# A change to a kernel

A Trainium2 kernel in Tile. Each change is traced through the code before it is run; then its result is given, and at the end why.

## The reference

~~~python
import math
import jax, jax.numpy as jnp
from jax import lax
import numpy as np
D_MODEL = 1024
BATCH = 1
SEQ = 1024
DEPTH = 1
CHUNK = 64
Q_BLOCK = 128
SB_HEADS = 8
SB_HEAD_DIM = 64
SB_WIDTH = SB_HEADS * SB_HEAD_DIM
DA_HEADS = 4
DA_HEAD_DIM = 64
DA_V_DIM = 2 * DA_HEAD_DIM
DA_QK_WIDTH = DA_HEADS * 2 * DA_HEAD_DIM
DA_V_WIDTH = DA_HEADS * DA_V_DIM
D_FF = 2816
N_SUB = 3
EPS = 1e-6
NEG = -1e30
IN_SIZES = (SB_WIDTH, SB_WIDTH, SB_WIDTH, DA_QK_WIDTH, DA_QK_WIDTH, DA_V_WIDTH, D_MODEL, D_MODEL)
IN_WIDTH = sum(IN_SIZES)
IN_SPLITS = tuple(int(v) for v in np.cumsum(IN_SIZES)[:-1])
kernel_name = "hybrid_stickbreak_diffattn_macaron_block"
def rms_norm(x, g):
    x32 = x.astype(jnp.float32)
    y = x32 * lax.rsqrt(jnp.mean(x32 * x32, axis=-1, keepdims=True) + EPS)
    return (y * g.astype(jnp.float32)).astype(x.dtype)
def swiglu(u, w_gate, w_up, w_down):
    return (jax.nn.silu(u @ w_gate) * (u @ w_up)) @ w_down
def to_blocks(t):
    b, h, s, d = t.shape
    return t.reshape(b, h, s // Q_BLOCK, Q_BLOCK, d).transpose(2, 0, 1, 3, 4)
def from_blocks(t):
    nb, b, h, qb, d = t.shape
    return t.transpose(1, 2, 0, 3, 4).reshape(b, h, nb * qb, d)
def stick_breaking_attention(q, k, v):
    s_len = q.shape[2]
    scale = 1.0 / math.sqrt(q.shape[-1])
    spos = jnp.arange(s_len)
    tpos = spos.reshape(s_len // Q_BLOCK, Q_BLOCK)
    def block(args):
        qi, ti = args
        z = jnp.einsum('bhqd,bhkd->bhqk', qi, k).astype(jnp.float32) * scale
        before = spos[None, :] < ti[:, None]
        log_fail = jnp.where(before, jax.nn.log_sigmoid(-z), 0.0)
        later = lax.cumsum(log_fail, axis=3, reverse=True) - log_fail
        w = jnp.where(before, jnp.exp(jax.nn.log_sigmoid(z) + later), 0.0)
        return jnp.einsum('bhqk,bhkd->bhqd', w.astype(v.dtype), v)
    return from_blocks(lax.map(block, (to_blocks(q), tpos)))
def differential_attention(q1, q2, k1, k2, v, lam):
    s_len = q1.shape[2]
    n_heads = q1.shape[1]
    scale = 1.0 / math.sqrt(q1.shape[-1])
    slopes = jnp.asarray(2.0 ** (-8.0 * (np.arange(n_heads) + 1) / n_heads), dtype=jnp.float32)
    spos = jnp.arange(s_len)
    tpos = spos.reshape(s_len // Q_BLOCK, Q_BLOCK)
    def block(args):
        qi1, qi2, ti = args
        allowed = (spos[None, :] // CHUNK) <= (ti[:, None] // CHUNK)
        dist = jnp.abs(ti[:, None] - spos[None, :]).astype(jnp.float32)
        bias = -slopes[:, None, None] * dist
        s1 = jnp.einsum('bhqd,bhkd->bhqk', qi1, k1).astype(jnp.float32) * scale + bias
        s2 = jnp.einsum('bhqd,bhkd->bhqk', qi2, k2).astype(jnp.float32) * scale + bias
        p = (jax.nn.softmax(jnp.where(allowed, s1, NEG), axis=-1)
             - lam * jax.nn.softmax(jnp.where(allowed, s2, NEG), axis=-1))
        return jnp.einsum('bhqk,bhkd->bhqd', p.astype(v.dtype), v)
    return from_blocks(lax.map(block, (to_blocks(q1), to_blocks(q2), tpos)))
def token_mixer(u, w_in, lq1, lk1, lq2, lk2, subln, w_branch_sb, w_branch_da, w_out, lambda_init):
    b, s, _ = u.shape
    proj = u @ w_in
    qa, ka, va, qd, kd, vd, ga, gd = jnp.split(proj, IN_SPLITS, axis=-1)
    def heads(t, h):
        return t.reshape(b, s, h, -1).transpose(0, 2, 1, 3)
    ya = stick_breaking_attention(heads(qa, SB_HEADS), heads(ka, SB_HEADS), heads(va, SB_HEADS))
    ya = ya.transpose(0, 2, 1, 3).reshape(b, s, SB_WIDTH)
    qd = qd.reshape(b, s, DA_HEADS, 2, DA_HEAD_DIM).transpose(0, 2, 3, 1, 4)
    kd = kd.reshape(b, s, DA_HEADS, 2, DA_HEAD_DIM).transpose(0, 2, 3, 1, 4)
    f32 = jnp.float32
    lam = (jnp.exp(jnp.sum(lq1.astype(f32) * lk1.astype(f32)))
           - jnp.exp(jnp.sum(lq2.astype(f32) * lk2.astype(f32))) + lambda_init)
    yd = differential_attention(qd[:, :, 0], qd[:, :, 1], kd[:, :, 0], kd[:, :, 1],
                                heads(vd, DA_HEADS), lam)
    yd = rms_norm(yd, subln) * (1.0 - lambda_init)
    yd = yd.transpose(0, 2, 1, 3).reshape(b, s, DA_V_WIDTH)
    merged = jax.nn.sigmoid(ga) * (ya @ w_branch_sb) + jax.nn.sigmoid(gd) * (yd @ w_branch_da)
    return merged @ w_out
def setup_inputs(seed: int = 0) -> dict:
    key = jax.random.key(seed)
    ks = jax.random.split(key, 24)
    f32 = jnp.float32
    def dense(k, shape, fan_in):
        return jax.random.normal(k, shape, f32) * fan_in ** -0.5
    L, D, F = DEPTH, D_MODEL, D_FF
    return {
        "x": jax.random.normal(ks[0], (BATCH, SEQ, D), f32),
        "c": jax.random.normal(ks[1], (BATCH, D), f32),
        "w_ada": dense(ks[2], (L, D, N_SUB * 3 * D), D),
        "b_ada": 0.01 * jax.random.normal(ks[3], (L, N_SUB * 3 * D), f32),
        "norm_pre": 1.0 + 0.05 * jax.random.normal(ks[4], (L, N_SUB, D), f32),
        "norm_post": 1.0 + 0.05 * jax.random.normal(ks[5], (L, N_SUB, D), f32),
        "ffn1_w_gate": dense(ks[6], (L, D, F), D),
        "ffn1_w_up": dense(ks[7], (L, D, F), D),
        "ffn1_w_down": dense(ks[8], (L, F, D), F),
        "w_in": dense(ks[9], (L, D, IN_WIDTH), D),
        "da_lambda_q1": 0.1 * jax.random.normal(ks[10], (L, DA_HEAD_DIM), f32),
        "da_lambda_k1": 0.1 * jax.random.normal(ks[11], (L, DA_HEAD_DIM), f32),
        "da_lambda_q2": 0.1 * jax.random.normal(ks[12], (L, DA_HEAD_DIM), f32),
        "da_lambda_k2": 0.1 * jax.random.normal(ks[13], (L, DA_HEAD_DIM), f32),
        "da_subln": 1.0 + 0.05 * jax.random.normal(ks[14], (L, DA_V_DIM), f32),
        "w_branch_sb": dense(ks[15], (L, SB_WIDTH, D), SB_WIDTH),
        "w_branch_da": dense(ks[16], (L, DA_V_WIDTH, D), DA_V_WIDTH),
        "w_out": dense(ks[17], (L, D, D), D),
        "ffn2_w_gate": dense(ks[18], (L, D, F), D),
        "ffn2_w_up": dense(ks[19], (L, D, F), D),
        "ffn2_w_down": dense(ks[20], (L, F, D), F),
    }
def reference(x, c, w_ada, b_ada, norm_pre, norm_post, ffn1_w_gate, ffn1_w_up, ffn1_w_down,
              w_in, da_lambda_q1, da_lambda_k1, da_lambda_q2, da_lambda_k2, da_subln,
              w_branch_sb, w_branch_da, w_out, ffn2_w_gate, ffn2_w_up, ffn2_w_down):
    b = x.shape[0]
    h = x
    for l in range(DEPTH):
        lambda_init = 0.8 - 0.6 * math.exp(-0.3 * l)
        mod = (jax.nn.silu(c) @ w_ada[l] + b_ada[l]).reshape(b, N_SUB, 3, D_MODEL)
        def sublayer(h, i, fn, resid_w):
            shift = mod[:, i, 0, None, :]
            scale = mod[:, i, 1, None, :]
            gate = mod[:, i, 2, None, :]
            u = rms_norm(h, norm_pre[l, i]) * (1.0 + scale) + shift
            return h + resid_w * gate * rms_norm(fn(u), norm_post[l, i])
        h = sublayer(h, 0, lambda u: swiglu(u, ffn1_w_gate[l], ffn1_w_up[l], ffn1_w_down[l]), 0.5)
        h = sublayer(h, 1, lambda u: token_mixer(u, w_in[l], da_lambda_q1[l], da_lambda_k1[l],
                                                 da_lambda_q2[l], da_lambda_k2[l], da_subln[l],
                                                 w_branch_sb[l], w_branch_da[l], w_out[l],
                                                 lambda_init), 1.0)
        h = sublayer(h, 2, lambda u: swiglu(u, ffn2_w_gate[l], ffn2_w_up[l], ffn2_w_down[l]), 0.5)
    return h
_drawn_inputs = setup_inputs
def setup_inputs(seed=0):
    import zlib
    import numpy as np
    out = dict(_drawn_inputs(seed))
    spreads = {}
    factors = {'b_ada': 3.752,
     'da_lambda_q1': 198.08,
     'da_subln': 3.326,
     'da_lambda_q2': 40.2,
     'da_lambda_k2': 8.0}
    for name, (base, spread) in spreads.items():
        noise = np.random.default_rng([zlib.crc32(name.encode()), seed]).standard_normal(out[name].shape)
        drawn = base * np.exp(spread * noise) if base else spread * noise
        out[name] = __import__('jax').numpy.asarray(drawn.astype(out[name].dtype))
    for name, factor in factors.items():
        out[name] = (out[name] * factor).astype(out[name].dtype)
    return out
~~~

## The kernel

This version passes the check below. Parts that the changes do not touch are left out, as marked.

~~~python
import math
from contextlib import ExitStack
import numpy as np
import concourse.bacc as bacc
import concourse.bass as bass
import concourse.tile as tile
from concourse import mybir
from concourse.bass_utils import run_bass_kernel_spmd
from concourse.masks import make_identity
F32 = mybir.dt.float32
F32R = mybir.dt.float32r
BF16 = mybir.dt.bfloat16
AF = mybir.ActivationFunctionType
ALU = mybir.AluOpType
PSUM = bass.MemoryType.PSUM
DRAM = bass.MemoryType.DRAM
P = 128
D = 1024
S = 1024
NK = D // P
NT = S // P
HALF = 512
DFF = 2816
NFF = DFF // P
EPS = 1e-6
NEG = -1e30
DA_HEADS = 4
HD = 64
LAMBDA_INIT = 0.8 - 0.6 * math.exp(-0.3 * 0)
NPAIR = NFF // 2
ROWS = 4
QT = 13
NFIRST = 3
STEPS = ((6, 8, 10), (0, 3, 6, 9), (1, 3, 5, 7), (2, 6, 9), (2, 5, 8), (4, 6, 8))
STG = 6
SB = 6
EXP_LN_TABLE = 6
SCALE = 1.0 / math.sqrt(HD)
def build(ctx, tc, A, out):
    nc = tc.nc
    V, ACT, PE, POOL, SP = nc.vector, nc.scalar, nc.tensor, nc.gpsimd, nc.sync
    const = ctx.enter_context(tc.tile_pool(name="const", bufs=1))
    dram = ctx.enter_context(tc.tile_pool(name="dram", bufs=1, space=DRAM))
    upool = ctx.enter_context(tc.tile_pool(name="upool", bufs=1))
    wpool = ctx.enter_context(tc.tile_pool(name="wpool", bufs=1))
    extra = {}
# ... lines 47 to 54 stand in the diff
    eps, lnb, warm = (few[:, n:n + 1] for n in range(3))
    V.memset(eps, EPS)
    V.memset(lnb, -32.0 * math.log(2.0))
    h_dram = [dram.tile([NT, P, D], F32, name=f"h_dram{i}") for i in range(2)]
    def bank_bufs(tag):
        return {"bufs": 6} if tag == "pa" else {}
    c_dram = dram.tile([1, D], F32, name="c_dram")
    def mod_sum(w, c, col, add, scale=1.0):
        return V.tensor_tensor_reduce(out=w, in0=w, in1=c, scale=scale, scalar=add, op0=ALU.mult, op1=ALU.add, accum_out=col)
    def mod_col(mp, j, c, add, scale=None):
        t = const.tile([P, NK], F32, name=f"modcol{j}")
        for k in range(NK):
            w = mp.tile([P, D], F32, name="wada", tag="row", bufs=ROWS - 1)
            SP.dma_start(w, A["wada"][j * NK + k])
            mod_sum(w, c, t[:, k:k + 1], add[:, k:k + 1], 1.0 if scale is None else scale[:, k:k + 1])
            yield
        return t
    def pre_cols(i):
        return badaT[:, (3 * i + 1) * NK:(3 * i + 2) * NK], npreT[:, i * NK:(i + 1) * NK]
    def post_cols(i):
        return badaT[:, (3 * i + 2) * NK:(3 * i + 3) * NK], npostT[:, i * NK:(i + 1) * NK]
    def prepare_pre(i):
        add, scale = pre_cols(i)
        return V.scalar_tensor_tensor(add, add, 1.0, scale, ALU.add, ALU.mult)
    def prepare_cols():
        for i in range(3):
            if i > 0:
                prepare_pre(i)
            add, scale = post_cols(i)
            V.tensor_scalar_mul(scale, scale, 1.0 if i == 1 else 0.5)
            V.tensor_mul(add, add, scale)
    def silu_c(mp):
        c = mp.tile([P, D], F32, name="csil", tag="csil")
        SP.dma_start(c, c_dram.broadcast_to([P, D]))
        return c
    def mods(mp, i, c):
        b = yield from mod_col(mp, 3 * i, c, badaT[:, 3 * i * NK:(3 * i + 1) * NK])
        a = yield from mod_col(mp, 3 * i + 1, c, *pre_cols(i))
        ab[i] = a, b
    def mod_gate(mp, i, c):
        g = yield from mod_col(mp, 3 * i + 2, c, *post_cols(i))
        row = dram.tile([1, D], F32, name=f"g_dram{i}")
        SP.dma_start(row.rearrange("o (k p) -> p (o k)", p=P), g)
        gates[i] = row.broadcast_to([P, D])
    ab, gates = {}, {}
    after = []
    started = []
    made = []
    def split(src, pool=None, tag="ws", bufs=4, eng=V):
        raw = wpool.tile([P, D], F32, name="raw", tag="raw", bufs=2)
        SP.dma_start(raw, src)
        h = (pool or wpool).tile([P, D], F32R, name="wsH", tag=tag + "H", bufs=bufs)
        l = (pool or wpool).tile([P, D], F32R, name="wsL", tag=tag + "L", bufs=bufs)
        made[:] = ACT.copy(h, raw).ins, eng.tensor_sub(l, raw, h.bitcast(F32)).ins
        return h, l
    def rstd_of(src, parts=1):
        junk = mpool.tile([P, D + 64], BF16, name="junk", tag="junk", bufs=1)
        ss = mpool.tile([P, 2], F32, name="ss", tag="ss", bufs=4)
        w = D // parts
        for n in range(parts):
            ACT.activation(junk[:, n * w:(n + 1) * w], src[:, n * w:(n + 1) * w], AF.Square, scale=1.0 / 32.0, accum_out=ss[:, n:n + 1])
        if parts == 2:
            V.tensor_add(ss[:, 0:1], ss[:, 0:1], ss[:, 1:2])
        sq = mpool.tile([P, 1], F32, name="sq", tag="sq", bufs=4)
        ACT.activation(sq, ss[:, 0:1], AF.Sqrt, bias=eps)
        r = mpool.tile([P, 1], F32, name="rs", tag="rs", bufs=4)
        V.reciprocal(r, sq)
# ... lines 122 to 132 left out
    def modulate(mp, ps, k, half, ab, mtag="u32", bufs=3, eng=V):
        a, b = ab
        u32 = mp.tile([P, HALF], F32, name="u32", tag=mtag, bufs=bufs)
        ACT.activation(u32, ps, AF.Identity, bias=b[:, k:k + 1], scale=a[:, k:k + 1])
# ... lines 137 to 140 left out
    def transposed(psum, hn, k, half, tag):
        ps = psum.tile([P, HALF], F32, name="tps", tag=tag, **bank_bufs(tag))
        for q in range(4):
            PE.transpose(ps[:, q * P:(q + 1) * P], hn[4 * half + q][:, k * P:(k + 1) * P], ident)
        return ps
    def transpose_half(mp, psum, hn, half, ab, ks=range(NK), tag="gu", **kw):
# ... lines 147 to 149 left out
    def mm3(ps, pairs):
        n = len(pairs)
        for i, ((aH, aL), (bH, bL)) in enumerate(pairs):
            PE.matmul(ps, aH, bH, start=i == 0, stop=False)
            PE.matmul(ps, aH, bL, start=False, stop=False)
            PE.matmul(ps, aL, bH, start=False, stop=i == n - 1)
# ... lines 156 to 158 left out
    def rstds(pool, srcs):
        n = len(srcs)
        ss = pool.tile([P, 4], F32, name="ss4", tag="ss4", bufs=2)
        for j, src in enumerate(srcs):
            junk = mpool.tile([P, D + 64], BF16, name="junk", tag="junk", bufs=1)
            ACT.activation(junk[:, :D], src, AF.Square, scale=1.0 / 32.0, accum_out=ss[:, j:j + 1])
            yield
        sq = pool.tile([P, 4], F32, name="sq4", tag="sq4", bufs=2)
        ACT.activation(sq[:, :n], ss[:, :n], AF.Sqrt, bias=eps)
        r = pool.tile([P, 4], F32, name="rs4", tag="rs4", bufs=2)
        V.reciprocal(r[:, :n], sq[:, :n])
        return r
    def post_norm_tile(y, g, res, dst, parts=1, tail=False):
        r = rstd_of(y, parts)
        cuts = [slice(0, HALF), slice(HALF, D)] if tail else [slice(0, D)]
        for c in cuts:
            V.scalar_tensor_tensor(y[:, c], y[:, c], r, g[:, c], ALU.mult, ALU.mult)
        for c in cuts:
            V.tensor_add(y[:, c], y[:, c], res[:, c])
            SP.dma_start(dst[:, c], y[:, c])
    def halves(pool, src, tag, bufs, w=HALF, eng=V):
# ... lines 180 to 183 left out
        ACT.copy(h, src)
# ... lines 185 to 188 left out
    def half1_blocks(pools, fp, psum, hn, abi, tag, taken=None):
# ... lines 190 to 197 left out
        def tile(n):
            return fp.tile([P, HALF], F32, name=n, tag="q", bufs=QT)
        def put(n, j, t):
            h, l = TB[n]
            h, l = h[j], l[j]
            ACT.copy(h, t)
            V.tensor_sub(l, t, h.bitcast(F32))
        def block(n, k, half, scale, bias, tag):
            t = tile(n)
            ACT.activation(t, transposed(psum, hn, k, half, tag), AF.Identity, bias=bias, scale=scale)
            return t
        b22, t2, early = [], [], set()
        for j in range(4):
            t1 = block("t1", j, 0, a[:, j:j + 1], 0.0, "pa")
            b22.append(block("b22", j + 4, 1, a[:, j + 4:j + 5], b[:, j + 4:j + 5], tag))
            t2.append(tile("t2"))
# ... lines 214 to 216 left out
            if j in kept:
                V.tensor_sub(t2[j], kept.pop(j), t2[j])
                early.add(j)
# ... lines 220 to 239 left out
    def product(ps, w, bs, first, blocks=range(4)):
        H, L = w
        for k in blocks:
            ks = slice(k * P, (k + 1) * P)
            bH, bL = bs(k)
            PE.matmul(ps, H[:, ks], bH, start=first and k == 0, stop=False, skip_group_check=not first)
            PE.matmul(ps, H[:, ks], bL, start=False, stop=False, skip_group_check=not first)
            PE.matmul(ps, L[:, ks], bH, start=False, stop=k == 3, skip_group_check=not first)
    class Matrix:
# ... lines 249 to 254 left out
        def raw_halves(self, src, raw, **kw):
            if raw is None:
                raw = wpool.tile([P, 2, HALF], F32, name="raw", tag="raw", bufs=2)
                SP.dma_start(raw, src)
            self.r1 = raw
            return halves(wpool, raw.rearrange("p a b -> p (a b)"), "ws", 4, D, **kw)
        def sums(self, late, again, tag="s"):
            r1 = self.r1
            if again:
                pool, t = (wpool, "raw") if tag == "s" else (late, "r0")
                r1 = pool.tile([P, 2, HALF], F32, name="raw", tag=t, bufs=2)
                SP.dma_start(r1, self.src[:, 0:2])
            r2 = self.r2 = self.fp.tile([P, 2, HALF], F32, name="raw2", tag="raw2", bufs=2)
            SP.dma_start(r2, self.src[:, 2:4])
# ... lines 269 to 274 left out
            for j, n in ((1, "S1"), (0, "S2")):
                h, l = H[:, j * HALF:(j + 1) * HALF], L[:, j * HALF:(j + 1) * HALF]
                ACT.copy(h, s21[:, j])
# ... lines 278 to 315 left out
        def copy11(self):
            self.c11 = self.q()
            return ACT.copy(self.c11, self.bank)
# ... lines 319 to 328 left out
        def p6(self):
            product(self.bank, self.w["S2"], block_of("T2"), False)
            self.c12 = self.q()
            ACT.copy(self.c12, self.bank)
        def p5(self):
# ... lines 334 to 336 left out
            self.copied = ACT.copy(self.c22, self.b)
# ... lines 338 to 362 left out
    def rest_first(late, ms, done):
        for i, m in enumerate(ms[:2]):
# ... lines 365 to 367 left out
            if i:
                ms[2].sums(late, True)
            m.p3()
            m.p7()
        for m in ms[:2]:
            m.p4()
        ms[2].sums34()
        ms[2].last()
        for i in range(2, len(ms)):
            m, nxt = ms[i], ms[i + 1] if i + 1 < len(ms) else None
# ... lines 378 to 390 left out
        done(len(ms) - 1)
# ... lines 392 to 404 left out
    def store_queue(c):
        return POOL if c == NPAIR - 1 else SP
# ... lines 407 to 410 left out
    def down_sums(fp, late, src, c, hd):
        r1 = wpool.tile([P, 2, HALF], F32, name="raw", tag="raw", bufs=2)
        SP.dma_start(r1, src[:, 0:2])
        r2 = fp.tile([P, 2, HALF], F32, name="raw2", tag="raw2", bufs=2)
        SP.dma_start(r2, src[:, 2:4])
# ... lines 416 to 423 left out
    def ffn(wg, wu, wd, start, pending, steps_fn, per_pair, steps2_fn, i, res_src, dst):
        hd = {}
        with tc.tile_pool(name="ffa", bufs=1, side="left", reuse_waits="tile") as fp, \
                tc.tile_pool(name="ffa_ps", bufs=1, space=PSUM, reuse_waits="tile") as psum:
# ... lines 428 to 434 left out
            with tc.tile_pool(name="fft", bufs=1, side="left", reuse_waits="tile") as tp, ExitStack() as more:
# ... lines 436 to 441 left out
                with tc.tile_pool(name="ffs", bufs=1, side="left", reuse_waits="tile") as sp:
# ... lines 443 to 446 left out
                pools.append(more.enter_context(tc.tile_pool(name="fft2", bufs=1, side="left", reuse_waits="tile")))
# ... lines 448 to 454 left out
                with tc.tile_pool(name="late", bufs=1, side="right", reuse_waits="tile") as late:
# ... lines 456 to 482 left out
        with tc.tile_pool(name="ffb0", bufs=1, side="left", reuse_waits="tile") as np_, \
                tc.tile_pool(name="ffb", bufs=1, side="left", reuse_waits="tile") as fp, \
                tc.tile_pool(name="nrm", bufs=1, side="left", reuse_waits="tile") as nrm, \
                tc.tile_pool(name="ffb_ps", bufs=4, space=PSUM, reuse_waits="tile") as psum:
# ... lines 487 to 495 left out
            def raw(n, c, cols=slice(0, HALF)):
                t = fp.tile([P, HALF], F32, name="stg", tag="stg", bufs=STG)[:, cols]
                loads.append(SP.dma_start(t, (A[wd][c][:, B[n]] if n in B else hd[n, c])[:, cols]))
                return t
            def mm(ps, s, t, ts, first, last, check, part=(0, 1, 2)):
                (sH, sL), (tH, tL) = s, t
                for n, (a, b) in enumerate(((sH, tH), (sH, tL), (sL, tH))):
                    if n in part:
                        PE.matmul(ps, a[:, ts], b, start=first and n == 0, stop=last and n == 2, skip_group_check=not check)
            copies = []
            y = [y_tile(t) for t in range(NT)]
            d0, d1 = slice(0, HALF), slice(HALF, D)
            banks = {}
            def finish(t):
                res = np_.tile([P, D], F32, name="res", tag="res", bufs=res_bufs)
                SP.dma_start(res, res_src(t))
# ... lines 512 to 515 left out
            def finish_all(ts):
                res, late = {}, []
                def load_res(t):
                    res[t] = np_.tile([P, D], F32, name="res", tag="res", bufs=res_bufs)
                    SP.dma_start(res[t], res_src(t))
                def moved():
                    with tc.issue_after(loads[-1].ins):
                        while late:
                            late.pop(0)()
# ... lines 525 to 528 left out
                for j, t in enumerate(ts):
                    V.scalar_tensor_tensor(y[t], y[t], r[:, j:j + 1], grow, ALU.mult, ALU.mult)
                    V.tensor_add(y[t], y[t], res[t])
                    moved()
                    late.append(lambda t=t: SP.dma_start(dst(t), y[t]))
                    if j + 2 < len(ts):
                        late.append(lambda t=ts[j + 2]: load_res(t))
# ... lines 536 to 546 left out
            for p, (sn, tn, bk) in enumerate((("A11", "B11", "A"), ("A12", "B21", "B"), ("S2", "T2", "A"), ("S1", "T1", "B"),
# ... lines 548 to 550 left out
                if p == 2:
                    SP.dma_start(grow, gates[i])
# ... lines 553 to 555 left out
                if p < 6:
                    for c in range(NPAIR):
# ... lines 558 to 567 left out
                        def block(c, s, t, ms=range(4), **kw):
                            for m in ms:
                                mm(bank[m], s, t, slice(m * P, (m + 1) * P), fresh and c == 0, c == NPAIR - 1, fresh, **kw)
                        if p == 0 and c < STG // 2:
                            block(c, s, t, part=(0,))
                            held.append((c, s, t))
# ... lines 574 to 576 left out
                        elif p == 5 and c >= NPAIR - 3:
                            block(c, s, t, (0, 1))
                            held.append((c, s, t))
# ... lines 580 to 584 left out
                else:
# ... lines 586 to 589 left out
                    for h in range(2):
                        for c in range(NPAIR):
# ... lines 592 to 597 left out
                            with ExitStack() as ahead:
# ... lines 599 to 601 left out
                                r = raw(sn, c, slice(h * 256, (h + 1) * 256))
                                s = halves(fp, r, "sb", SB, 256)
                                if h == 0:
                                    ts.append(halves(fp, raw(tn, c), "tb", NPAIR))
                            for m in range(2):
                                mm(bank[2 * h + m], s, ts[c], slice(m * P, (m + 1) * P), False, c == NPAIR - 1, False)
                            if h == 1:
                                next(turned, None)
                        for m in (2 * h, 2 * h + 1):
                            ACT.copy(y[4 + m][:, d0], bank[m])
# ... lines 612 to 621 left out
                for m in range(4):
                    if p == 0:
                        ACT.copy(y[m][:, d0], bank[m])
                    elif p == 1:
                        V.tensor_add(y[m][:, d0], bank[m], y[m][:, d0])
                    elif p == 2:
                        ACT.copy(y[m][:, d1], bank[m])
                    elif p == 3:
                        copies.append((V.tensor_copy if m % 2 else ACT.copy)(y[4 + m][:, d1], bank[m]).ins)
# ... lines 631 to 634 left out
                    elif p == 5:
                        copies.append(V.tensor_add(y[4 + m][:, d1], bank[m], y[4 + m][:, d1]).ins)
# ... lines 637 to 650 left out
    def load_x(t):
        xt.append(y_tile(t))
        SP.dma_start(xt[t], A["x"][t * P:(t + 1) * P, :])
    def start0(fp, psum, mats):
        with tc.tile_pool(name="ff0", bufs=1, side="left", reuse_waits="tile") as sp:
            start0_(sp, fp, psum, mats)
    def start0_(sp, fp, psum, mats):
        ccol = sp.tile([P, NK], F32, name="ccol", tag="ccol")
        SP.dma_start(ccol, A["ccol"])
# ... lines 660 to 662 left out
        SP.dma_start(colsT, A["colsT"])
# ... lines 664 to 677 left out
        for h in range(2):
            ps = psum.tile([P, HALF], F32, name="cps", tag="pa", bufs=6)
            for k in range(4):
                PE.matmul(ps[:, k * P:(k + 1) * P], ccol[:, 4 * h + k:4 * h + k + 1].broadcast_to([P, P]), ident, start=True, stop=True)
            spread.append((c[:, h * HALF:(h + 1) * HALF], ps))
        acol = const.tile([P, NK], F32, name="acol0")
        bcol = const.tile([P, NK], F32, name="bcol0")
        ab[0] = acol, bcol
        rows, raws = {}, {}
        def load_row(j):
            rows[j] = sp.tile([P, D], F32, name="w0", tag="row", bufs=10)
            SP.dma_start(rows[j], A["wada"][j])
        def load_raw(i):
            raws[i] = sp.tile([P, 2, HALF], F32, name="raw0", tag="raw0", bufs=4)
            SP.dma_start(raws[i], mats[i].src[:, 0:2])
# ... lines 693 to 701 left out
        def scale(k):
            add, mul = pre_cols(0)
            return on_v(mod_sum, rows[NK + k], c, acol[:, k:k + 1], add[:, k:k + 1], mul[:, k:k + 1])
        ss = sp.tile([P, NT], F32, name="ss8", tag="ss8")
        sq = sp.tile([P, NT], F32, name="sq8", tag="sq8")
        rs = sp.tile([P, NT], F32, name="rs8", tag="rs8")
        def square(t):
            junk = mpool.tile([P, D + 64], BF16, name="junk", tag="junk", bufs=1)
            on_a(ACT.activation, junk[:, :D], xt[t], AF.Square, scale=1.0 / 32.0, accum_out=ss[:, t:t + 1])
        def root(t0, t1):
            on_a(ACT.activation, sq[:, t0:t1], ss[:, t0:t1], AF.Sqrt, bias=eps)
        def inverse(t0, t1):
            on_v(V.reciprocal, rs[:, t0:t1], sq[:, t0:t1])
# ... lines 715 to 719 left out
        def weights(m, raw):
# ... lines 721 to 724 left out
            on_a(ACT.copy, H, flat)
# ... lines 726 to 744 left out
        scale(0)
        ps = transposed(psum, xt, 0, 0, "y")
        for k in range(NK):
            pool, tag, bufs = (sp, "u32", 3) if k < 4 else (fp, "q", QT)
            u32 = pool.tile([P, HALF], F32, name="u32", tag=tag, bufs=bufs)
            on_a(ACT.activation, u32, ps, AF.Identity, bias=bcol[:, k:k + 1], scale=acol[:, k:k + 1])
# ... lines 751 to 753 left out
            on_a(ACT.copy, H, u32)
# ... lines 755 to 767 left out
            if k + 1 < NK:
# ... lines 769 to 772 left out
                scale(k + 1)
# ... lines 774 to 801 left out
        started.append(queued["V"])
        SP.dma_start(c_dram, c[0:1, :])
# ... lines 804 to 825 left out
def mixer(e):
# ... lines 827 to 831 left out
    V, ACT, PE, POOL, SP = nc.vector, nc.scalar, nc.tensor, nc.gpsimd, nc.sync
# ... lines 833 to 837 left out
    with tc.tile_pool(name="mixa", bufs=1, side="left", reuse_waits="tile") as pa, \
            tc.tile_pool(name="mix_ps", bufs=2, space=PSUM, reuse_waits="tile") as psum, stack:
        lo, hi = slice(0, HD), slice(HD, P)
        class Job:
# ... lines 842 to 854 left out
            def product(self, ps, pairs):
                n = len(pairs)
                for i, ((aH, aL), (bH, bL)) in enumerate(pairs):
                    PE.matmul(ps, aH, bH, start=i == 0, stop=False)
                    yield
                    PE.matmul(ps, aH, bL, start=False, stop=False)
                    yield
                    PE.matmul(ps, aL, bH, start=False, stop=i == n - 1)
# ... lines 863 to 873 left out
        class QJob(Job):
            def __init__(self, block, scale):
                super().__init__([A["win"][block]])
                self.scale = scale
            def half(self, half):
# ... lines 879 to 881 left out
                sl = slice(half * HALF, (half + 1) * HALF)
                ps = yield from self.columns(half)
                for i, (rh, rl) in enumerate(((lo, hi), (hi, lo))):
                    ACT.mul(q[rh, i, sl], ps[rh], self.scale)
                    V.scalar_tensor_tensor(q[rl, i, sl], ps[rh], self.scale, q[rh, i, sl].bitcast(F32), ALU.mult, ALU.subtract)
        class KJob(Job):
            def __init__(self, block):
                super().__init__([A["win"][block]])
            def half(self, half):
# ... lines 891 to 894 left out
                sl = slice(half * HALF, (half + 1) * HALF)
                ps = yield from self.columns(half)
                for i, (rh, rl) in enumerate(((lo, hi), (hi, lo))):
                    ACT.copy(kd[rh, i, sl], ps[rh])
# ... lines 899 to 901 left out
        class GateJob(Job):
# ... lines 903 to 905 left out
            def half(self, half):
                ps = yield from self.columns(half)
                gt = pa.tile([P, HALF], F32, name="gt", tag="gt", bufs=2)
                ACT.copy(gt, ps)
                SP.dma_start(self.dst[:, half * HALF:(half + 1) * HALF], gt)
        class VJob(Job):
# ... lines 912 to 914 left out
            def half(self, half):
                if half == 0:
                    self.out = pa.tile([P, NT, 4, 2, HD] if self.sb else [P, NT, 2, 256], F32R, name="v", tag="v")
                v = self.out
                for t in range(4 * half, 4 * half + 4):
                    ts = slice((t % 4) * P, (t % 4 + 1) * P)
                    ps = psum.tile([P, HALF], F32, name="vps", tag="z", bufs=3)[:, :256]
                    pairs = []
                    for k in range(NK):
                        uH, uL = U[k, half]
                        cs = slice((k % 4) * 256, (k % 4 + 1) * 256)
                        wH, wL = self.w[k // 4]
                        pairs.append(((uH[:, ts], uL[:, ts]), (wH[:, cs], wL[:, cs])))
                    yield from self.product(ps, pairs)
                    src = ps.rearrange("p (h d) -> p h d", d=HD) if self.sb else ps
                    H, L = (v[:, t, :, 0], v[:, t, :, 1]) if self.sb else (v[:, t, 0], v[:, t, 1])
                    ACT.copy(H, src)
# ... lines 932 to 945 left out
        def advance_(n):
            for _ in range(n):
                while jobs:
# ... lines 949 to 953 left out
                    jobs.pop(0)
        def qk(q, k, i, qb, c0, c1):
            z = psum.tile([P, HALF], F32, name="z", tag="z", bufs=3)[:, :c1 - c0]
            qs = slice(qb * P, (qb + 1) * P)
            kd, kl = k
            PE.matmul(z, q[:, i, qs], kd[:, i, c0:c1], start=True, stop=False)
            last_pe[0] = PE.matmul(z, q[:, i, qs], kl[:, i, c0:c1], start=False, stop=True)
            return z
        def pieces(qb):
            L = (qb + 1) * P
            return L, [(c0, min(c0 + HALF, L)) for c0 in range(0, L, HALF)]
        hook = [None]
        def av(w0, w1, j, fill):
            def transpose(g):
                ps = psum.tile([P, 2, 256], F32, name="trp", tag="tr", bufs=2)
                for i in range(2):
                    kb = 2 * g + i
                    ks = slice(kb * P, (kb + 1) * P)
                    if kb <= 2 * j:
                        PE.transpose(ps[:, i, :P], w0[:, ks], ident)
                    last_pe[0] = PE.transpose(ps[:, i, P:] if kb <= 2 * j else ps[:, i, :P], w1[:, ks], ident)
# ... lines 975 to 977 left out
                ACT.copy(h, ps)
                V.tensor_sub(l, ps, h.bitcast(F32))
                return tH, tL
            def group(low, g, t):
                for i in range(2):
                    kb = 2 * g + i
                    last = kb == 2 * j + 1
                    qs = slice(P, 256) if last else slice(0, 256)
                    mms(low, kb, t[:, i, :P] if last else t[:, i], qs, kb == 0 and not low, last and low == 1)
            def hooked():
                if hook[0] is not None:
                    hook[0]()
                    hook[0] = None
            nxt = transpose(0)
            mms = yield
            if j == 0:
                hooked()
            for g in range(j + 1):
                tH, tL = nxt
                if g < j:
                    nxt = transpose(g + 1)
                    if g == j - 1:
                        hooked()
                fill(2)
                group(0, g, tH)
                if g:
                    group(1, g - 1, low)
                low = tL
            group(1, j, low)
        def run_av(it, mms):
            try:
                it.send(mms)
            except StopIteration:
                pass
        def y_dst(branch, k, rows, j):
            return y_d[branch, j // 2, k // 2, rows, k % 2, (j % 2) * 256:(j % 2 + 1) * 256]
        def sb_weights(hp, par, j, q, k, fill):
            ws = []
            for qb in (2 * j, 2 * j + 1):
                L, cuts = pieces(qb)
                be = mp.tile([P, S], F32, name="be", tag="wa", bufs=4)
                f = mp.tile([P, S], F32, name="f", tag="wb", bufs=2)
                for c0, c1 in cuts:
                    z = qk(q, k, par, qb, c0, c1)
                    if c1 == L:
                        PE.matmul(z[:, c1 - P - c0:], identb, mask_sb, start=False, stop=True, skip_group_check=True)
                    ACT.activation(be[:, c0:c1], z, AF.Sigmoid)
                    last_act[0] = ACT.activation(f[:, c0:c1], z, AF.Sigmoid, scale=-1.0)
                    fill(1)
                yield
                fr = f[:, :L][:, ::-1]
                V.tensor_tensor_scan(fr, fr, fr, 1.0, ALU.mult, ALU.bypass)
                V.tensor_mul(be[:, :L - 1], be[:, :L - 1], f[:, 1:L])
                ws.append(be)
            yield ws
        def sb_out(hp, par, j, it, vt, fill):
            h = 2 * hp + par
            pav = psum.tile([P, HALF], F32, name="pav", tag="av", bufs=1)
            def mms(low, kb, w, qs, first, last):
                PE.matmul(pav[:, qs], vt[:, kb, h % 4].rearrange("p a d -> p (a d)"), w, start=first, stop=last)
            run_av(it, mms)
            y = mp.tile([P, 256], F32, name="ysb", tag="y32", bufs=2)
            ACT.copy(y[:HD], pav[hi, :256])
            V.tensor_add(y[:HD], pav[lo, :256], y[:HD])
            SP.dma_start(y_dst(0, hp, (lo, hi)[par], j), y[:HD])
        def da_weights(h, j, q, k, fill):
# ... lines 1044 to 1049 stand in the diff
                    ex = mp.tile([P, S], F32, name="ex", tag="wa" if m == 0 else "wb", bufs=4 if m == 0 else 2)
                    mx = mp.tile([P, 2], F32, name="mx", tag="mx", bufs=4)
                    for i, (c0, c1) in enumerate(cuts):
                        z = qk(q, k, m, qb, c0, c1)
                        V.tensor_tensor_reduce(out=ex[:, c0:c1], in0=z, in1=dist[:, S - L + c0:S - L + c1], op0=ALU.subtract,
                                               op1=ALU.max, scale=1.0, scalar=NEG, accum_out=mx[:, i:i + 1])
                        fill(1)
                    nm = mp.tile([P, 1], F32, name="nm", tag="nm", bufs=4)
                    if len(cuts) == 2:
                        V.tensor_max(mx[:, 0:1], mx[:, 0:1], mx[:, 1:2])
                    V.tensor_scalar_mul(nm, mx[:, 0:1], -slope)
                    sm = mp.tile([P, 1], F32, name="sm", tag="sm", bufs=4)
                    ACT.activation(ex[:, :L], ex[:, :L], AF.Exp, bias=nm, scale=slope, accum_out=sm)
                    r = mp.tile([P, 1], F32, name="r", tag="r", bufs=4)
                    V.reciprocal(r, sm)
                    es.append(ex)
                    rs.append(r)
                r2 = mp.tile([P, 1], F32, name="r2", tag="r2", bufs=4)
                V.tensor_mul(r2, rs[1], lam)
                V.tensor_scalar_mul(es[1][:, :L], es[1][:, :L], r2)
                V.scalar_tensor_tensor(es[0][:, :L], es[0][:, :L], rs[0], es[1][:, :L], ALU.mult, ALU.subtract)
                ws.append(es[0])
            return ws
        def da_out(h, j, it, vt, fill):
            pav = psum.tile([P, HALF], F32, name="pav", tag="av", bufs=1)
            o = pav[:, :256]
            def mms(low, kb, w, qs, first, last):
                cs = slice((h % 2) * P, (h % 2 + 1) * P)
                last_pe[0] = PE.matmul(o[:, qs], vt[:, kb, 0, cs], w, start=first, stop=last)
# ... lines 1079 to 1101 stand in the diff
            h = u - 4
            slope = 2.0 ** (-8.0 * (h + 1) / DA_HEADS)
            return QJob(12 + h, SCALE / slope), KJob(16 + h)
        cur = qk_jobs(0)
        vjob = VJob(0, 0)
        first = [cur[0], cur[1], vjob]
        with tc.issue_after(n.after[0][10 * NPAIR].ins):
            for job in first:
                job.load()
        half1 = n.pending(pa, psum, tag="tr", mtag="gt", bufs=2)
        for half in range(2):
            for job in first:
                for i, _ in enumerate(job.half(half)):
                    if half == 0 and job is vjob and i >= 32 and i % 8 == 0:
                        next(half1, None)
            if half == 0:
                list(half1)
        n.yp.close()
        mp = stack.enter_context(tc.tile_pool(name="mixb", bufs=1, side="right", reuse_waits="tile"))
        identb = mp.tile([P, P], BF16, name="identb")
        V.tensor_copy(identb, ident)
        mask_sb = mp.tile([P, P], BF16, name="mask_sb")
        SP.dma_start(mask_sb, A["mask_sb"])
        dist = mp.tile([P, S], F32, name="dist")
        SP.dma_start(dist, A["dist"])
        subT = mp.tile([P, 16], F32, name="subT")[:, :1]
        SP.dma_start(subT, A["subT"])
        subs = mp.tile([P, 1], F32, name="subs")
# ... lines 1130 to 1139 stand in the diff
            V.reduce_sum(d, lq, axis=mybir.AxisListType.X)
            ex = mp.tile([P, 1], F32, name=f"le{i}")
            ACT.activation(ex, d, AF.Exp)
            e2.append(ex)
        V.tensor_sub(lam, e2[0], e2[1])
        V.tensor_scalar_add(lam, lam, LAMBDA_INIT)
        gates = [GateJob(g // 8, g % 8) for g in range(16)]
        for job in gates[-4:]:
            job.order = (1, 0)
        n_gates = [1, 1, 2, 2, 2, 2, 2, 4]
        carry = None
        order = ExitStack()
        for u in range(8):
            sb = u < 4
            if u == 4:
                with tc.issue_after(last_act[0].ins):
                    load = ACT.add_instruction(mybir.InstLoadActFuncSet(
                        name=nc.get_next_instruction_name(), engine=ACT.engine, act_func_set_id=EXP_LN_TABLE))
                order.enter_context(tc.issue_after(load.ins if hasattr(load, "ins") else load))
            unit_jobs = []
            nxt = None
            if u < 7:
                nxt = qk_jobs(u + 1)
                unit_jobs += nxt
            for _ in range(n_gates[u]):
                unit_jobs.append(gates.pop(0))
            jobs.extend(unit_jobs)
            total = 48 * len(jobs) - (24 if u == 7 else 0)
            steps = [(par, j) for par in range(2) for j in range(NT // 2)] if sb else [(0, j) for j in range(NT // 2)]
            wt = [.5, .5, .5, 1, 3] if u == 7 else [1] * (len(steps) + 1)
            points = sum(wt[si + 1] * (2 * (j + 1) + (not sb)) + wt[si] * sum(len(pieces(qb)[1]) for qb in (2 * j, 2 * j + 1)) * (1 if sb else 2)
                         for si, (_, j) in enumerate(steps))
            done[0] = 0
            seen = [0]
            def fill(n):
                seen[0] += n * wt[si]
                advance(max(0, min(total, int(total * seen[0] / points)) - done[0]))
            q, k = cur[0].out, cur[1].out
            if u == 7:
                y0 = [pa.tile([P, 2, 2, HALF], F32, name="y0", tag=t, bufs=2) for t in ("q", "kd")]
                for kp in range(2):
                    SP.dma_start(y0[0][:, kp], y_d[0, 0, kp])
            keep[0] = u == 7
            for si, (par, j) in enumerate(steps):
                if sb:
                    blocks = sb_weights(u, par, j, q, k, fill)
                    next(blocks)
                if carry is not None:
                    next(carry[0])
                if sb:
                    next(blocks)
                    done_ws = []
                    hook[0] = lambda: done_ws.append(next(blocks))
                else:
                    ws = da_weights(u - 4, j, q, k, fill)
                if carry is not None:
                    carry[1]()
                if sb:
                    if hook[0] is not None:
                        hook[0]()
                        hook[0] = None
                    ws = done_ws[0]
                if si == 0 and u % 2 == 0 and u > 0:
                    vjob = VJob(u // 4, u % 4 // 2)
                    while vjob.step():
                        pass
                it = av(ws[0], ws[1], j, fill)
                if sb:
                    carry = it, lambda par=par, j=j, it=it, u=u, vt=vjob.out, fill=fill: sb_out(u, par, j, it, vt, fill)
                else:
# ... lines 1210 to 1217 stand in the diff
            cur = nxt
        for kp in range(2):
            SP.dma_start(y0[1][:, kp], y_d[1, 0, kp])
        while jobs:
            advance(1)
        order.close()
        def y_halves(src, br, kp):
            row = []
            for i in range(2):
                H, L = n.u_tile("H", br * 4 + kp * 2 + i, 1), n.u_tile("L", br * 4 + kp * 2 + i, 1)
                ACT.copy(H, src[:, i])
                V.tensor_sub(L, src[:, i], H.bitcast(F32))
                row.append((H, L))
            return row
        ys0 = [[x for kp in range(2) for x in y_halves(y0[br][:, kp], br, kp)] for br in range(2)]
    n.open_y()
    with stack0, tc.tile_pool(name="mrg", bufs=1, side="left", reuse_waits="tile") as mp, \
            tc.tile_pool(name="mrg_ps", bufs=4, space=PSUM, reuse_waits="tile") as psum:
        hn = []
        grow = mp.tile([P, D], F32, name="grow1", tag="grow")
        SP.dma_start(grow, n.gates[1])
        for half in range(2):
            sl = slice(half * HALF, (half + 1) * HALF)
            ys = [] if half else ys0
            behind = ExitStack()
            if half:
                for ins in turn:
                    behind.enter_context(tc.issue_after(ins))
            with behind:
                for br in range(2 * half):
                    row = []
                    for kp in range(2):
                        raw = mp.tile([P, 2, HALF], F32, name="yraw", tag="yraw", bufs=2)
                        SP.dma_start(raw, y_d[br, half, kp])
                        row += y_halves(raw, br, kp)
                    ys.append(row)
            mT = []
            for c2 in range(NK // 2):
                wb = [split(A[w][c2]) for w in ("wbs", "wbd")]
                for ci in range(2):
                    c = 2 * c2 + ci
                    parts = []
                    for br in range(2):
                        wH, wL = wb[br]
                        gt = mp.tile([P, HALF], F32, name="gt2", tag="gt2", bufs=4)
                        SP.dma_start(gt, g_d[br, c, :, sl])
                        with tc.issue_after(turn[0]) if half and c2 == 0 else ExitStack():
                            ACT.activation(gt, gt, AF.Sigmoid)
                        ps = psum.tile([P, HALF], F32, name="bps", tag="gu")
                        mm3(ps, [((wH[:, k * 256 + ci * P:k * 256 + (ci + 1) * P], wL[:, k * 256 + ci * P:k * 256 + (ci + 1) * P]),
                                  ys[br][k]) for k in range(4)])
                        V.tensor_mul(gt, ps, gt)
                        parts.append(gt)
                    V.tensor_add(parts[0], parts[0], parts[1])
                    mH = mp.tile([P, HALF], F32R, name="mH", tag=f"mH{c}")
                    mL = mp.tile([P, HALF], F32R, name="mL", tag=f"mL{c}")
                    ACT.copy(mH, parts[0])
                    V.tensor_sub(mL, parts[0], mH.bitcast(F32))
                    mT.append((mH, mL))
            y = [n.y_tile(4 * half + t) for t in range(4)]
            for q in range(2):
                ns = slice(q * HALF, (q + 1) * HALF)
                wo = [split(A["wo"][q, kp], *((mp, "wx", 2) if q == 1 and kp < 2 else ())) for kp in range(4)]
# ... lines 1281 to 1284 left out
                for t in range(4):
                    ts = slice(t * P, (t + 1) * P)
# ... lines 1287 to 1290 left out
                    ACT.copy(y[t][:, ns], ps)
                    if q == 1:
                        tt = 4 * half + t
                        res = mp.tile([P, D], F32, name="res2", tag="res2", bufs=2)
                        SP.dma_start(res, n.h_dram[0][tt])
# ... lines 1296 to 1348 left out
~~~

## The check

Each version is built for the chip and then run in the instruction-level simulator with its race detector on. The run must end, and the outputs must be finite and agree with the reference within bounds. A version can fail by a data race, a semaphore race, a deadlock, NaN or inf, wrong values, a read of memory that it has not written, or a refusal by the build. The simulator fills memory that was never written with NaN and refuses most reads of bytes that still belong to an earlier tile. Tile gives a tile its slot at its first write; tiles of one tag take their slots in the order in which the code first writes them, while other ready work may be reordered; a deadlock over slots is found when the kernel is built. The race detector takes semaphore waits and drains, with what follows from them, as order. Queue order serves between TensorE's matmuls and transposes, except in the row-tile case below; on another engine it does not order a compute instruction's write after an earlier compute instruction's read, whatever the distance. It also counts as data races, when nothing orders them, two engines on one PSUM bank and 32-partition quadrant, reads included; two matmuls from different row tiles of one tiling mode into one bank and quadrant; and two Pool instructions in which different Q7 cores both read or both write the same 16 partitions, the cores being counted from each operand's start partition. A wait on an engine's compute instruction covers its earlier compute instructions. Most reads of SBUF or PSUM bytes last written under another tensor's name are refused, padding included.

## Change 1, to the kernel above

~~~diff
--- before.py
+++ after.py
@@ -47,8 +47,8 @@
     mpool = ctx.enter_context(tc.tile_pool(name="mpool", bufs=1))
     ident = const.tile([P, P], F32, name="ident")
     make_identity(nc, ident)
-    ones = const.tile([P, P], F32, name="ones")
-    V.memset(ones, 1.0)
+    ones = const.tile([P, P], F32R, name="ones")
+    V.memset(ones.bitcast(F32), 1.0)
     colsT = const.tile([P, 128], F32, name="colsT")
     badaT, npreT, npostT = colsT[:, :72], colsT[:, 72:96], colsT[:, 96:120]
     few = const.tile([P, 24], F32, name="few")
@@ -1044,6 +1044,8 @@
             slope = 2.0 ** (-8.0 * (h + 1) / DA_HEADS)
             ws = []
             for qb in (2 * j, 2 * j + 1):
+                if qb % 2:
+                    next_norm()
                 L, cuts = pieces(qb)
                 es, rs = [], []
                 for m in range(2):
@@ -1079,23 +1081,35 @@
                 if not low:
                     PE.matmul(o[:, qs], vt[:, kb, 1, cs], w, start=False, stop=False)
             run_av(it, mms)
-            ms = mp.tile([P, 280], F32, name="ms", tag="ms", bufs=1)[:, :256]
             y = mp.tile([P, 256], F32, name="yda", tag="y32", bufs=2)
-            ACT.activation(ms, o, AF.Square)
+            sq = mp.tile([P, 256], F32, name="sq", tag="ln", bufs=1)
+            msH = mp.tile([P, 256], F32R, name="msH", tag="msH", bufs=1)
+            msL = mp.tile([P, 280], F32R, name="msL", tag="ms", bufs=1)[:, :256]
+            ACT.activation(sq, o, AF.Square)
+            ACT.copy(msH, sq)
             ACT.copy(y, o)
+            V.tensor_sub(msL, sq, msH.bitcast(F32))
             fill(1)
-            pn = psum.tile([P, HALF], F32, name="pn", tag="z", bufs=3)[:, :256]
-            PE.matmul(pn, n.ones, ms, start=True, stop=True)
-            V.tensor_scalar(ms, pn, 1.0 / P, EPS, ALU.mult, ALU.add)
-            ln = mp.tile([P, 256], F32, name="ln", tag="ln", bufs=1)
-            ACT.activation(ln, ms, AF.Ln, scale=2.0 ** -64)
-            ACT.activation(ln, ln, AF.Exp, scale=-0.5, bias=n.lnb)
-            V.tensor_mul(ms, ms, ln)
-            V.tensor_mul(ms, ms, ln)
-            V.tensor_scalar(ms, ms, -0.5, 1.5, ALU.mult, ALU.add)
-            V.scalar_tensor_tensor(ln, ln, subs, ms, ALU.mult, ALU.mult)
-            V.tensor_mul(y, y, ln)
-            SP.dma_start(y_dst(1, h, slice(0, P), j), y)
+            def norm():
+                pn = psum.tile([P, HALF], F32, name="pn", tag="z", bufs=3)[:, :256]
+                PE.matmul(pn, n.ones, msH, start=True, stop=False)
+                PE.matmul(pn, n.ones, msL, start=False, stop=True)
+                ms = mp.tile([P, 280], F32, name="ms", tag="ms", bufs=1)[:, :256]
+                V.tensor_scalar(ms, pn, 1.0 / P, EPS, ALU.mult, ALU.add)
+                ln = mp.tile([P, 256], F32, name="ln", tag="ln", bufs=1)
+                ACT.activation(ln, ms, AF.Ln, scale=2.0 ** -64)
+                ACT.activation(ln, ln, AF.Exp, scale=-0.5, bias=n.lnb)
+                V.tensor_mul(ms, ms, ln)
+                V.tensor_mul(ms, ms, ln)
+                V.tensor_scalar(ms, ms, -0.5, 1.5, ALU.mult, ALU.add)
+                V.scalar_tensor_tensor(ln, ln, subs, ms, ALU.mult, ALU.mult)
+                V.tensor_mul(y, y, ln)
+                SP.dma_start(y_dst(1, h, slice(0, P), j), y)
+            norms.append(norm)
+        norms = []
+        def next_norm():
+            if norms:
+                norms.pop(0)()
         def qk_jobs(u):
             if u < 4:
                 return QJob(u, SCALE), KJob(4 + u)
@@ -1130,10 +1144,10 @@
         V.tensor_scalar_mul(subs, subT, 1.0 - LAMBDA_INIT)
         lam = mp.tile([P, 1], F32, name="lam")
         e2 = []
+        lqk = mp.tile([P, 4 * HD], F32, name="lqk", tag="ln", bufs=1)
         for i in range(2):
-            lq = mp.tile([P, HD], F32, name=f"lq{i}", tag="lq", bufs=2)
+            lq, lk = lqk[:, 2 * i * HD:(2 * i + 1) * HD], lqk[:, (2 * i + 1) * HD:(2 * i + 2) * HD]
             SP.dma_start(lq, A[f"lq{i + 1}"].broadcast_to([P, HD]))
-            lk = mp.tile([P, HD], F32, name=f"lk{i}", tag="lk", bufs=2)
             SP.dma_start(lk, A[f"lk{i + 1}"].broadcast_to([P, HD]))
             V.tensor_mul(lq, lq, lk)
             d = mp.tile([P, 1], F32, name=f"ld{i}")
@@ -1210,8 +1224,10 @@
                     carry = it, lambda j=j, it=it, u=u, vt=vjob.out, fill=fill: da_out(u - 4, j, it, vt, fill)
             if u == 7:
                 si = len(steps)
+                next_norm()
                 next(carry[0])
                 carry[1]()
+                next_norm()
             if nxt is not None:
                 while any(x in jobs for x in nxt):
                     advance(1)
~~~

### Trace

1. Hunks in order.
- Const pool: `ones` [128,128] changes from F32 to F32R, same 512 B per partition; its memset goes through `ones.bitcast(F32)`.
- `da_weights`: `next_norm()` is called once per call, at the odd `qb`.
- `da_out`: `sq` (tag `ln`, one slot), `msH` (new tag, one slot) and `msL` (tag `ms`, one slot) replace the F32 `ms`. The `pn` matmul becomes two F32R matmuls. Everything from `pn` to the store moves into `norm()`, appended to `norms`.
- Lambda setup: `lqk` [128,256] in tag `ln` replaces tags `lq` and `lk`.
- End of `u == 7`: `next_norm()` before and after the last `carry`.

2. `ones`. The writer is the VectorE memset on a bitcast view of the same tile, covering all 128 columns, so name and bytes agree. The readers printed are `PE.matmul(pn, n.ones, msH…)` and the `msL` one. Both operands are now F32R, as in the kernel's `mm3`. The value 1.0 survives any rounding. Could the build object that an F32R matmul operand had an F32-typed writer? The other F32R operands printed are written by `ACT.copy`, `ACT.mul`, `tensor_sub` or `scalar_tensor_tensor` at F32R. No printed line decides this, and the Trainium skill does not say. It stays a residual risk. Another use of `ones` in unprinted lines cannot be judged.

3. Which norm runs when. In unit 4, step 0: `next(carry[0])` starts the last stick-breaking transposes, `da_weights` calls `next_norm` on an empty list, and `carry[1]()` is `sb_out`, which appends nothing. Step 1: the list is empty again at odd `qb`; `carry[1]()` is `da_out` for (h=0, j=0), so one entry. Step 2: `da_weights` pops norm (0,0) at `qb = 5`, then `da_out` (0,1) appends. The list never holds more than one entry, and norm k always precedes `da_out` k+1 in code.

4. Across units and at the end. Unit 5 step 0 pops norm (0,2), then `da_out` (0,3) appends; step 1 pops it. In unit 7, step 3 pops norm (3,1), then `da_out` (3,2) appends. After the loop over steps, `next_norm()` runs norm (3,2), `carry[1]()` runs `da_out` (3,3), and the last `next_norm()` runs norm (3,3). Sixteen outputs, sixteen norms. `h`, `j`, `y`, `msH` and `msL` are locals of each `da_out` call, so the closure keeps the right ones. `norms` and `next_norm` are bound before the first call of `da_weights`.

5. Tag `ms`, one slot. Order of first writes: `msL` 0, `ms` 0, `msL` 1, `ms` 1. `ms` 0 is first written by `V.tensor_scalar(ms, pn, …)`, which needs the second matmul, the last reader of `msL` 0. Release therefore precedes the write, with no cycle. `msL` 1 is written by `V.tensor_sub` in the next `da_out`, after norm 0's last read of `ms`, the `scalar_tensor_tensor`. Does either wait on something later? No: all prerequisites were emitted earlier.

6. Tag `ln`, one slot: `lqk`, `sq` 0, `ln` 0, `sq` 1, and so on. `sq` 0 has readers `ACT.copy(msH, sq)` and `V.tensor_sub(msL, sq, …)`. `ln` 0 is first written by `ACT.activation(ln, ms, AF.Ln…)`, which depends on the matmul of `msL`, hence on that subtraction. `sq` 1 waits for `V.tensor_mul(y, y, ln)` of norm 0, emitted before it. `msH` 1 waits for the first matmul of norm 0, also earlier. Had two norms been outstanding, these slots would cycle; step 3 rules that out.

7. Tag `y32`, two slots. `y` k lives from `da_out` k to the store in norm k, and `da_out` k+1 comes after that store in code. At the transition, `ysb` tiles have their store emitted inside `sb_out`. At most one tile is open, so two slots suffice.

8. PSUM. `pn` takes tag `z` (three slots) between the two `qb` rounds. The earlier `z` tiles are read by `tensor_tensor_reduce` in the preceding `qb`, already emitted. The two matmuls are adjacent, with `start=True` then `stop=True`, covering the same 256 columns. No fill comes between. The Trainium skill's PSUM page says a first matmul clears the written bits of its whole bank and quadrants; the tile owns that bank, so no other group is cleared. `pav` is read by `Square` and by `ACT.copy(y, o)`, both in `da_out`, so its one slot is freed as before.

9. Values. `msH + msL` rebuilds the square, the `ones` matmul sums over partitions, and `1/P` plus EPS follows unchanged. `msH` cols 0–255 and `msL` cols 0–255 are written whole; columns 256–279 of `msL` are not read. `msH.bitcast(F32)` is the same pattern as `h.bitcast(F32)` in `split`.

10. `lqk`. For i=0, `lq` is 0:64 and `lk` 64:128; for i=1 they are 128:192 and 192:256. Each slice is written by its own DMA before `tensor_mul` and `reduce_sum`. Both trips finish reading before `sq` 0, by the slot release.

11. Space. Tags `lq` and `lk` gave 2·256 + 2·256 = 1024 B. `msH` takes 256·4 = 1024 B. `ln` stays 1024 B and `ms` stays 280·4 = 1120 B. The net is zero bytes.

12. DRAM and table order. `y0[1]` loads `y_d[1, 0]` after the unit loop; its last writer, norm (3,1), is emitted in step 3, and Tile orders the store and load. The second-half reads come later still. All norms lie before `order.close()`, so the Ln and Exp activations stay behind the explicit table load. `norm` contains no `fill`, so the counts behind `points` keep their total.

13. Weighing. The riskiest new access is the one-slot reuse of `ms` and `ln` across a deferred norm. It is closed by `norms.pop(0)` in `da_weights` running before the next `carry[1]()`. No race, cycle, unwritten read or overflow was found. What remains is the F32-typed memset feeding an F32R operand at build time. The forecast is a pass.

Verdict before the run: it passes the check (chance of passing: 77 in 100).

### Result

The version passed the check. It also gave the right result on a Trainium2 chip.

## Why change 1 passed

A near version produced NaN or inf:

~~~text
NonfiniteError: y_d_6029 has 32768 nan elements, 25%
~~~

From that version to this one:

~~~diff
--- before.py
+++ after.py
@@ -1225,4 +1225,5 @@
             if u == 7:
                 si = len(steps)
+                next_norm()
                 next(carry[0])
                 carry[1]()
~~~

The decision is a count taken from the code: every `norms.append(norm)` needs one `norms.pop(0)()`, because `norm` now holds the only `SP.dma_start(y_dst(1, h, slice(0, P), j), y)`.

Head 3 is the risky place. In unit 7's last step, `da_weights` pops norm (3,1) and `carry[1]()` then appends norm (3,2). No further `da_weights` follows. The closing block must therefore drain two entries. The first `next_norm()` runs norm (3,2), `carry[1]()` appends norm (3,3), and the second `next_norm()` runs it. Sixteen outputs get sixteen norms.

The near version lacks the first of these calls. Its only closing pop takes norm (3,2) from a list of two, and norm (3,3) never runs. `y_dst` puts that store at `y_d[1, 1, 1, 0:128, 1, 256:512]`, which is 128 × 256 = 32768 elements. A `y_d[br, half, kp]` block holds 128 × 2 × 512 = 131072, and 32768 is 25% of it, as the message says. The unwritten quarter stays NaN and would be read by `SP.dma_start(raw, y_d[br, half, kp])`. That this load raised the error is likely; the message names only the tensor.

The trace in hindsight. The forecast was right. Step 4 decided it: it followed norms (3,2) and (3,3) through both closing calls and counted sixteen of each.

Step 6 is false in "Had two norms been outstanding, these slots would cycle". In the near version norm (3,2) was still pending when `da_out` for (3,3) appended its own, yet it built and failed by NaN. The matmuls that read the earlier `msH` and `msL` were ready work. Step 13 put the main risk on that slot reuse instead of on the drain.

The result settles step 2's doubt: the memset through `ones.bitcast(F32)` feeding an F32R matmul builds, and the result is right on the chip. Step 2 could not check unprinted uses of `ones`.

To carry over. When work that contains a store is deferred into a list and popped one entry per later step, count appends against pops through the final iteration and the code after the loop, and work out which DRAM block a missed pop would leave unwritten.
